# A change to a kernel

A Trainium2 kernel in raw Bass. Each change is traced through the code before it is run; then its result is given, and at the end why.

## The inputs

From the reference program:

~~~python
D_MODEL = 2048
BATCH = 1
SEQ = 256
DEPTH = 1
MIX_WIDTH = D_MODEL
SSM_WIDTH = MIX_WIDTH // 2
SSM_GROUP = 16
SSM_GROUPS = SSM_WIDTH // SSM_GROUP
SSM_STATE = 64
DT_MIN = 1e-3
DT_MAX = 1e-1
QK_NOPE_DIM = 128
QK_ROPE_DIM = 64
V_HEAD_DIM = 128
MLA_WIDTH = MIX_WIDTH - SSM_WIDTH
MLA_HEADS = MLA_WIDTH // V_HEAD_DIM
Q_LORA_RANK = D_MODEL // 4
KV_LORA_RANK = D_MODEL // 8
ROPE_THETA = 10000.0
Q_BLOCK = 128
IN_WIDTH = SSM_WIDTH + Q_LORA_RANK + KV_LORA_RANK + QK_ROPE_DIM
D_FF = ((8 * D_MODEL // 3 + 255) // 256) * 256
CONV_WIDTH = 3
RMS_EPS = 1e-6
_first_inputs = first_inputs
_narrow_inputs = first_inputs
CHUNK = 64
HEAD_DIM = 64
D_SSD = D_MODEL
D_RWKV = D_MODEL
D_MIX = D_SSD + D_RWKV
SSD_HEADS = D_SSD // HEAD_DIM
SSD_GROUPS = 4
SSD_HPG = SSD_HEADS // SSD_GROUPS
SSD_STATE = 128
CONV_WIDTH_2 = 4
D_XBC = D_SSD + 2 * SSD_GROUPS * SSD_STATE
RWKV_HEADS = D_RWKV // HEAD_DIM
DECAY_LORA = 96
AAA_LORA = 96
GATE_LORA = 256
GATED_NORM_EPS = 1e-5
def setup_inputs(seed=0):
    out = dict(first_inputs(seed))
    for name, value in second_inputs(seed + 1).items():
        if name != "x":
            out[name + "_2"] = value
    return out
def setup_inputs(seed=0):
    import zlib
    import numpy as np
    out = dict(_drawn_inputs(seed))
    spreads = {}
    factors = {}
    for name, (base, spread) in spreads.items():
        noise = np.random.default_rng([zlib.crc32(name.encode()), seed]).standard_normal(out[name].shape)
        drawn = base * np.exp(spread * noise) if base else spread * noise
        out[name] = __import__('jax').numpy.asarray(drawn.astype(out[name].dtype))
    for name, factor in factors.items():
        out[name] = (out[name] * factor).astype(out[name].dtype)
    return out
~~~

## The kernel

This version passes the check below. Parts that the changes do not touch are left out, as marked.

~~~python
import math
from contextlib import ExitStack
import numpy as np
import concourse.bass as bass
from concourse import mybir
F32 = mybir.dt.float32
F32R = mybir.dt.float32r
I32 = mybir.dt.int32
ALU = mybir.AluOpType
ACT = mybir.ActivationFunctionType
X = mybir.AxisListType.X
MUL, ADD, SUB, MAX, MIN = ALU.mult, ALU.add, ALU.subtract, ALU.max, ALU.min
T = 256
TH = 128
D = 2048
# ... lines 16 to 25 left out
NB = 4
# ... lines 27 to 67 left out
    def wait_ge(self, sem, value):
        if value > self.seen.get(sem.name, 0):
            self.seen[sem.name] = value
            self.e.wait_ge(sem, value)
# ... lines 72 to 80 left out
        self.reciprocal, self.tensor_reduce = e.reciprocal, e.tensor_reduce
# ... lines 82 to 124 left out
def timed(*items):
    n = 0
    for begin, g in items:
        while n < begin:
            n += 1
            yield
        for _ in g:
            n += 1
            yield
AFTER, PAIRS, ROUNDS = 25, 56, 20
def second_mixer(main, block, tail, after, *early):
    def heads(e):
        return timed(*((PAIRS + ROUNDS * b + 5 * e, chain(block(2 * b + e, 0), block(2 * b + e, 1))) for b in range(8)))
    tails = timed(*((PAIRS + ROUNDS * (i // 2 + 1) + 5 * (i % 2), tail(i)) for i in range(16)))
    afters = timed(*((AFTER + ROUNDS * b, after(b)) for b in range(8)))
    run(mix((main, 5), (heads(0), 1), (heads(1), 1), (tails, 1), (afters, 1), *((g, 1) for g in early)))
def first_mixer(main, pair, tables, output):
    pairs = [timed(*((6 * c + 3 * p, pair(c, p)) for c in range(8))) for p in range(2)]
# ... lines 143 to 148 stand in the diff
    norms = timed(*((36 + 3 * g, norm(g)) for g in range(4)))
    run(mix(*((g, 1) for g in more), (main, 1), (quads[0], 1), (quads[1], 1), (timed((3, turn)), 1), (norms, 1)))
def run(*gens):
# ... lines 152 to 165 left out
class Linear:
# ... lines 167 to 172 left out
        self.place = {}
# ... lines 174 to 189 left out
    def number(self, t):
        return self.n0 + t - self.t0
# ... lines 192 to 220 left out
    def __init__(self, count, chunks, weight, outs, n, eps, bank, late=False):
        self.chunks, self.weight, self.outs, self.n, self.eps, self.bank = chunks, weight, outs, n, eps, bank
        self.late = late
        self.id, self.q0, self.nk = len(count), sum(c.nk for c in count), len(chunks)
        self.x0 = sum(c.nk for c in count)
# ... lines 226 to 228 left out
def program(nc, d, out):
    with ExitStack() as ctx:
# ... lines 231 to 254 left out
        banks = [ctx.enter_context(nc.psum_tensor(f"bank{i}", [128, 512], F32))[:, :] for i in range(4)]
        b45 = ctx.enter_context(nc.psum_tensor("bank45", [128, 1024], F32))[:, :]
        banks += [b45[:, 0:512], b45[:, 512:1024]]
        b67 = ctx.enter_context(nc.psum_tensor("bank67", [128, 1024], F32))[:, :]
# ... lines 259 to 261 left out
        def signal(name):
            signals.append(Signal(ctx.enter_context(nc.semaphore(name))))
            return signals[-1]
        lin_pe = signal("lin_pe")
        hi_a, lo_v = signal("weight_hi_act"), signal("weight_lo_dve")
        norm_pe, norm_v, norm_a, norm_g = (signal(f"norm_{e}") for e in ("pe", "dve", "act", "pool"))
        ev_a, ev_v, res_v = signal("evacuated_act"), signal("evacuated_dve"), signal("residual_dve")
        once_v = signal("once_dve")
        s5_pe, s5_v, s5_a, s5_g = (signal(f"s5_{e}") for e in ("pe", "dve", "act", "pool"))
        mla_pe, mla_v, mla_a, mla_g = (signal(f"mla_{e}") for e in ("pe", "dve", "act", "pool"))
        glu_v, glu_a, glu_g = (signal(f"glu_{e}") for e in ("dve", "act", "pool"))
        sum_pe = signal("sum_pe")
        ffn_v, ffn_a, ffn_g = (signal(f"ffn_{e}") for e in ("dve", "act", "pool"))
        wkv_pe, wkv_v, wkv_a, wkv_g = (signal(f"wkv_{e}") for e in ("pe", "dve", "act", "pool"))
        dt_v, dt_a = signal("dt_dve"), signal("dt_act")
        ssd_pe, ssd_v, ssd_a, ssd_g = (signal(f"ssd_{e}") for e in ("pe", "dve", "act", "pool"))
        def landing(name):
            return ctx.enter_context(nc.semaphore(name))
        ld_cst, ld_vec = landing("ld_cst"), landing("ld_vec")
        ld_x = [landing(f"ld_x{i}") for i in range(4)]
        ld_c, ld_b = [landing("ld_cre"), landing("ld_cim")], [landing("ld_bre"), landing("ld_bim")]
        ld_bt = [landing("ld_btre"), landing("ld_btim")]
# ... lines 284 to 292 stand in the diff
            o, n = CST_AT[name]
            return cst[:, o + a:o + (n if b is None else b)]
        def W(name, i=0):
            o, n = VEC_AT[name]
            return vec[:, o + i:o + i + 1]
# ... lines 298 to 300 left out
        ident, ones, blk = C("ident"), C("ones"), C("blk")
# ... lines 302 to 304 left out
        ms, rr, rl = alloc(T), alloc(T), alloc(T)
# ... lines 306 to 374 left out
        rn4 = [alloc(2, 4) for _ in range(3)]
# ... lines 376 to 426 left out
        FOUR, TWO = (0, 1, 2, 3), (0, 1)
# ... lines 428 to 460 left out
        L_z = linear("w_z", 16, 16, TWO, lambda t: ssd_v["zs", t])
# ... lines 462 to 483 left out
        N_ssd = [Norm(norms, [z[:, 4 * g + i, :] for i in range(4)], ("ssd_norm_g_2", 4 * g),
# ... lines 485 to 487 left out
        N_last = Norm(norms, hchunks, ("norm_f_g_2", 0), hchunks, D, 1e-6, 7)
        def cut_of(N, i):
            return [norm_a["hi", N.x0 + i], (norm_g if N.on_pool(i) else norm_v)["lo", N.x0 + i]]
        def square_of(N, i):
            return xsq[:, i, :] if N is N_attn else (xb3 if N is N_two else sqb)[(N.q0 + i) % 2]
# ... lines 493 to 515 left out
        scale = float((128 + 64) ** -0.5)
        def tensor_program(pe):
            def linear(L, rhs, ready, *begin, free=(), done=None):
                for w in begin:
                    pe.wait_ge(*w)
                for what, t, kc, at_ in L.walk():
# ... lines 522 to 532 left out
                    elif what == "block":
                        j, w = at_
                        for r in ready(kc):
# ... lines 536 to 545 left out
                        if last or L.ends(t, kc):
                            m.then_inc(*lin_pe(*([("piece", j)] if L.ends(t, kc) else []),
                                               *([("tile", L.number(t))] if last else [])))
                    elif what == "done" and done:
                        done(t)
                    elif what == "step":
                        yield
# ... lines 553 to 558 stand in the diff
                for i in range(N.nk):
                    add_square(N, i)
            def add_total(N):
                pe.wait_ge(*(mla_g if N is N_mla else glu_g)["sum", 7])
                pe.matmul(banks[N.bank][:, 0:T], ones, total_of(N)[0], start=True, stop=True).then_inc(
                    *sum_pe((N.id,)))
            def squares(L, *Ns):
                return Lag(L, lambda t: None, lambda t: None, lambda t: [add_square(N, t) for N in Ns])
# ... lines 567 to 569 left out
            def first_squares():
                add_squares(N_attn)
# ... lines 572 to 636 left out
            def head(i):
                hd, hf = i // 2, i % 2
                n, b = 128 * (hf + 1), i % 4
                H = slice(hf * 128, hf * 128 + 128)
# ... lines 641 to 668 left out
            def mla():
# ... lines 670 to 672 left out
                pe.wait_ge(*norm_v["ms", N_q.id])
# ... lines 674 to 681 left out
                for hf in range(2):
                    for n in range(2):
# ... lines 684 to 686 left out
                        for k in range(2):
# ... lines 688 to 694 left out
                            if hf == 1 and n == 1:
                                m.then_inc(*lin_pe(("piece", j), *([("uv", hf, n)] if k else [])))
                            elif k:
                                m.then_inc(*lin_pe(("uv", hf, n)))
# ... lines 699 to 705 left out
            def spread(b, r):
                for hf in range(2):
                    for e in range(2):
                        m = pe.matmul(b[HALVES[e], hf * 128:hf * 128 + 128], r[:, hf, e:e + 1].broadcast_to([128, 64]),
                                      ident, start=True, stop=True)
                return m
            def prep(i):
# ... lines 713 to 740 left out
                spread(b, rn4[e]).then_inc(*wkv_pe(("rn", i)))
# ... lines 742 to 755 left out
            def block(i, hf):
# ... lines 757 to 767 left out
                pe.transpose(bA[:, 384:512], KK(i)[:, TS], ident).then_inc(*wkv_pe(("tk", i, hf)))
# ... lines 769 to 830 left out
            def tail(i):
# ... lines 832 to 849 left out
                spread(b2, rn4[2]).then_inc(*wkv_pe(("t4", i)))
# ... lines 851 to 880 left out
            def turn_dt():
# ... lines 882 to 885 left out
                for hf in range(2):
                    H = slice(hf * 128, hf * 128 + 128)
# ... lines 888 to 900 left out
            def turn_x(t0, t1):
                for t in range(t0, t1):
# ... lines 903 to 905 left out
                    for hf in range(2):
                        H = slice(hf * 128, hf * 128 + 128)
                        m = pe.transpose(b[:, H], xT[:, t, H], ident)
                    m.then_inc(*ssd_pe(("x", t)))
                    yield
            def quad(q):
                for i in (2 * q, 2 * q + 1):
# ... lines 913 to 915 left out
                    for e in range(2):
                        hd = 2 * i + e
                        m = pe.matmul(b[:, e * T:e * T + T], ident[96:128, 96 + hd:97 + hd].broadcast_to([32, 128]),
                                      cs_[96:128, :], start=True, stop=True)
                    m.then_inc(*ssd_pe(("sel", i)))
# ... lines 921 to 926 stand in the diff
                    pe.wait_ge(*ssd_v["xd", i])
                    if q:
                        pe.wait_ge(*ssd_v["s", i - 2])
# ... lines 930 to 932 left out
                    for e in range(2):
                        m = pe.matmul(yb[HALVES[e], 128:256], xd[:, 1, i * 128 + e * 64:i * 128 + e * 64 + 64],
                                      w[:, e, 256:384], start=False, stop=True)
# ... lines 936 to 942 stand in the diff
            for r in range(2):
                pe.wait_ge(ld_b[r], 16)
            before = chain(iter(range(1)),
# ... lines 946 to 949 left out
            run(linear(L_glu, nrhs, lambda kc: [glu_a["yhi", kc], glu_g["ylo", kc]],
                       free=[[res_v["mla", 14 + n]] for n in range(2)]))
# ... lines 952 to 966 left out
            second_mixer(main(), block, tail, after, iter(range(8)), last_squares(sums_),
                         timed((CLOSING, chain(turn_dt(), turn_cb(), turn_x(0, 13)))))
            gates = linear(L_z, nrhs, lambda kc: cut_of(N_two, kc), free=following(L_x[1], 7))
# ... lines 970 to 974 left out
            run(linear(L_outs, lambda kc: ysr[:, :, kc, :],
                       lambda kc: cut_of(N_ssd[kc // 4], kc % 4),
                       free=[[res_v["wkv", 12 + n]] for n in range(4)], done=sums_))
            for q in range(2):
                free = [[res_v["down2", 0, 12 + n] if q else res_v["ssd", 12 + n]] for n in range(4)]
                run(mix((linear(L_gu[q], nrhs, lambda kc: cut_of(N_ffn2, kc), free=free), 1),
                        (iter(()) if q else last_squares(sums_), 1)))
                if q:
                    sums_ = squares(L_down2[1], N_last)
# ... lines 984 to 989 stand in the diff
                while cuts[0] < min(j, len(weights.pieces)):
                    k = cuts[0]
                    cuts[0] += 1
                    v.wait_ge(*hi_a["hi", k])
                    v.tensor_tensor(lo_of(k), raw_of(k)[0], hi_of(k).bitcast(F32), SUB).then_inc(*lo_v(("lo", k)))
            def linear(L, done):
                for what, t, kc, at_ in L.walk():
                    if what == "piece" and L.step > 1:
                        cut_to(at_ + CUT)
                    elif what == "half" and L.step == 1:
                        cut_to(at_ + CUT - 1)
                    elif what == "done":
# ... lines 1002 to 1014 stand in the diff
                    if not isinstance(N.outs[i], tuple):
                        v.scalar_tensor_tensor(out=N.outs[i], in0=N.chunks[i], scalar=w, in1=rr, op0=MUL,
                                               op1=MUL).then_inc(*norm_v(("x", x)))
                        continue
                    if x >= 3:
                        v.wait_ge(*norm_a["hi", x - 3] if ("hi", x - 3) in norm_a.at else norm_v["x", x - 3])
                        v.wait_ge(*norm_g["lo", x - 3] if ("lo", x - 3) in norm_g.at else
                                  norm_v["lo" if ("lo", x - 3) in norm_v.at else "x", x - 3])
                    v.scalar_tensor_tensor(out=xb3[x % 3], in0=N.chunks[i], scalar=w, in1=rr, op0=MUL,
                                           op1=MUL).then_inc(*norm_v(("x", x)))
                    if not N.on_pool(i):
                        v.wait_ge(*norm_a["hi", x])
                        v.wait_ge(*norm_v.last)
                        v.tensor_tensor(N.outs[i][1], xb3[x % 3], N.outs[i][0].bitcast(F32), SUB).then_inc(
                            *norm_v(("lo", x)))
            def low(N):
                def lo(i):
                    v.wait_ge(*norm_a["hi", N.x0 + i])
# ... lines 1033 to 1036 left out
            def rate(N, *ready):
                for r in ready:
                    v.wait_ge(*r)
                v.wait_ge(*(sum_pe[N.id,] if N in (N_mla, N_ssm) else norm_pe["sq", N.q0 + N.nk - 1]))
                v.tensor_scalar(ms, banks[N.bank][:, 0:T], 1.0 / N.n, N.eps, MUL, ADD).then_inc(*norm_v(("ms", N.id)))
                v.wait_ge(*norm_v.last)
                v.reciprocal(rl, ms).then_inc(*norm_v(("rc", N.id)))
                yield
            def both_rates(*ready):
                for r in ready:
                    v.wait_ge(*r)
                v.wait_ge(*norm_pe["sq", N_two.q0 + 15])
                v.tensor_scalar(ms, banks[N_end.bank][:, 0:T], 1.0 / D, N_end.eps, MUL, ADD).then_inc(*norm_v())
                v.wait_ge(*norm_v.last)
                v.reciprocal(rr, ms).then_inc(*norm_v())
                v.wait_ge(*norm_v.last)
                v.scalar_tensor_tensor(out=rl, in0=banks[N_two.bank][:, 0:T], scalar=1.0 / D, in1=rr, op0=MUL,
                                       op1=MUL).then_inc(*norm_v())
                v.wait_ge(*norm_v.last)
                v.tensor_scalar(rl, rl, N_two.eps, None, ADD).then_inc(*norm_v())
                v.wait_ge(*norm_v.last)
                v.reciprocal(ms, rl).then_inc(*norm_v())
                v.wait_ge(*norm_v.last)
                v.tensor_tensor(rl, ms, rr, MUL).then_inc(*norm_v(("rc", N_two.id)))
# ... lines 1061 to 1063 left out
                v.wait_ge(*norm_a["rr", N_end.id])
                for i in range(16):
                    v.wait_ge(*norm_v["lo", N_two.x0 + i])
                    v.scalar_tensor_tensor(out=h[:, i, :], in0=h[:, i, :], scalar=W("final_norm_w", i), in1=rr, op0=MUL,
                                           op1=MUL).then_inc(*norm_v(("x", N_end.x0 + i)))
                    if i % 2:
                        yield
            def scaled(dst, bank, L, t, N, *name):
                v.wait_ge(*lin_pe["tile", L.number(t)])
                v.wait_ge(*norm_a["rr", N.id])
                v.tensor_tensor(dst, banks[bank][:, 0:T], rl, MUL).then_inc(*ev_v(name))
# ... lines 1075 to 1079 left out
            def residual(*key):
                def done(t):
                    L, n = key[-1], key[:-1]
                    v.wait_ge(*lin_pe["tile", L.number(t)])
                    v.wait_ge(*res_v.last)
                    bank = banks[L.banks[t % len(L.banks)]]
                    v.tensor_tensor(h[:, t, :], h[:, t, :], bank[:, 0:T], ADD).then_inc(*res_v())
                    v.wait_ge(*res_v.last)
                    v.tensor_tensor(h[:, t, :], h[:, t, :], bank[:, T:2 * T], ADD).then_inc(*res_v((*n, t)))
                return done
            def rated(N, *key):
                def done(t):
                    L, n = key[-1], key[:-1]
                    x = xb3[t % 2]
                    v.wait_ge(*lin_pe["tile", L.number(t)])
                    v.wait_ge(*norm_a["rr", N.id])
                    v.wait_ge(*res_v.last)
                    v.tensor_tensor(x, banks[L.banks[t % len(L.banks)]][:, 0:T], rl, MUL).then_inc(*res_v())
                    v.wait_ge(ld_x2[t // 8], 16)
                    v.wait_ge(*res_v.last)
                    v.tensor_tensor(h[:, t, :], h[:, t, :], x, ADD).then_inc(*res_v((*n, t)))
# ... lines 1101 to 1116 left out
            def s5_params():
# ... lines 1118 to 1136 left out
                v.reciprocal(k["den"], k["den"]).then_inc(*s5_v())
# ... lines 1138 to 1184 left out
            def s5_k0():
                yield
                v.wait_ge(*s5_pe["k0"])
                v.tensor_tensor(K0.rearrange("p c (q o) -> p c q o", q=4),
                                banks[4][:, 0:256].rearrange("p (c o) -> p c o", c=8).unsqueeze(2).broadcast_to(
                                    [128, 8, 4, 32]),
                                C("bm4").unsqueeze(1).unsqueeze(3).broadcast_to([128, 8, 4, 32]), MUL).then_inc(
# ... lines 1192 to 1366 left out
            def raw_shift(L, t, ps):
# ... lines 1368 to 1373 left out
                v.tensor_tensor(shp[x % 2], ps[:, 0:T], rl, MUL).then_inc(*wkv_v(("raw", x)))
# ... lines 1375 to 1384 left out
            def small(t):
                raw_shift(L_sm, t, bank_of(L_sm, t))
                if t == 0:
                    R = slice(96, 128)
                    v.wait_ge(*wkv_v.last)
                    v.tensor_scalar(scr[0][R, :], shp[0][R, :], W("dtb")[R, :], None, ADD).then_inc(*wkv_v(("dt",)))
# ... lines 1391 to 1395 left out
            def steps_dt():
# ... lines 1397 to 1409 left out
                v.reciprocal(w, w).then_inc(*dt_v())
# ... lines 1411 to 1435 left out
                v.tensor_tensor_scan(cs_[R, :], C("ones", 0, 1)[R, :].broadcast_to([32, T]), p, 0.0, MUL,
                                     ADD).then_inc(*dt_v(("cs",)))
# ... lines 1438 to 1445 left out
            def prep(i):
# ... lines 1447 to 1459 left out
                v.reciprocal(rn[:, :, 0:2], rn[:, :, 0:2]).then_inc(*wkv_v(("rn", i)))
# ... lines 1461 to 1490 left out
            def solve(b):
# ... lines 1492 to 1499 left out
                for e in range(2):
                    bk = banks[2 + e][:, :].rearrange("p (j t) -> p t j", j=4)
                    for c in range(4):
                        Q = slice(32 * c, 32 * c + 32)
                        v.tensor_tensor(XA[Q, :, e:8:2], bk[Q, 32 * c:32 * c + 32, :],
                                        s32[Q, :].unsqueeze(2).broadcast_to([32, 32, 4]), MUL).then_inc(
# ... lines 1506 to 1512 left out
            def block(i, hf):
# ... lines 1514 to 1524 left out
                v.tensor_tensor(mk.rearrange("p e a b -> p e (a b)"),
                                pair_.rearrange("p (e x) -> p e x", e=2)[:, :, 0:384],
                                m3.unsqueeze(1).broadcast_to([128, 2, 384]), MUL).then_inc(*wkv_v(("mk", i, hf)))
# ... lines 1528 to 1555 left out
            def tail(i):
# ... lines 1557 to 1572 left out
                v.reciprocal(rn, rn).then_inc(*wkv_v(("t4", i)))
# ... lines 1574 to 1579 left out
                v.tensor_scalar(s1, s1, W("rwkv_gn_w_2", i), W("rwkv_gn_b_2", i), MUL, ADD).then_inc(*wkv_v())
# ... lines 1581 to 1584 left out
            def gated(t):
                v.wait_ge(*lin_pe["tile", L_g2[t // 2].number(t // 2 * 2 + 1)])
                v.wait_ge(*wkv_v["out", t])
                v.tensor_tensor(VV(t), VV(t), bank_of(L_g2[t // 2], t), MUL).then_inc(*wkv_v(("gate", t)))
            def conv4(t):
                s, ps = cvb[t % 2], shp[t % 2]
                L = L_x[t >= 6] if t < 16 else L_bc
                v.wait_ge(*lin_pe["tile", L.number(t)])
# ... lines 1593 to 1598 left out
                v.tensor_tensor(ps, bank_of(L, t)[:, 0:T], rl, MUL).then_inc(*ssd_v(("raw", t)))
                v.wait_ge(*ssd_v.last)
                v.wait_ge(*ssd_a["id", t])
# ... lines 1602 to 1647 left out
            def quad(q):
# ... lines 1649 to 1662 left out
                for i in (2 * q, 2 * q + 1):
                    w = sw[i % 2]
                    v.wait_ge(*ssd_a["w", i])
                    v.wait_ge(*ssd_v["cb", i // 4])
                    v.tensor_tensor(w, w, cbm[:, i // 4, :].unsqueeze(1).broadcast_to([128, 2, 384]), MUL).then_inc(
# ... lines 1668 to 1673 stand in the diff
                                           in1=banks[4 + i % 2][:, 0:T], op0=MUL, op1=ADD).then_inc(*ssd_v(("s", i)))
                for i in (2 * q, 2 * q + 1):
                    v.wait_ge(*ssd_v["s", i])
# ... lines 1677 to 1679 left out
            def halves_of_y():
                for n in range(2):
                    for i in range(8 * n, 8 * n + 8, 2):
                        v.wait_ge(*ssd_a["vv", i])
                        v.tensor_tensor(vvr[:, 1, i, :], yl[:, i, :], vvr[:, 0, i, :].bitcast(F32), SUB).then_inc(
                            *ssd_v(("vv", i)))
                    yield
            def norm_ssd(g):
# ... lines 1688 to 1695 stand in the diff
            v.tensor_scalar(omm, vec[:, o0:o0 + 52], -1.0, 1.0, MUL, ADD).then_inc(*once_v(("omm",)))
            v.tensor_tensor(w12, WR("final_norm_w"), WR("norm1_g_2"), MUL).then_inc(*once_v(("w12",)))
            run(s5_params())
# ... lines 1699 to 1717 left out
            for q in range(2):
                up = Lag(L_up[q], sum_up, conv)
                run(mix((linear(L_up[q], up), 1), (iter(()) if q else rate(N_ffn, ev_v.last), 1)))
# ... lines 1721 to 1729 left out
            second_mixer(main(), block, tail, after, steps_dt(), both_rates(ffn_v.last),
                         timed((CLOSING, chain(turn_dt(), turn_cb(), turn_x(0, 13)))))
            def z_done(t):
                if t == 5:
                    for b in (6, 7):
                        v.wait_ge(st_y[b % 3], 16 * (b // 3 + 1))
# ... lines 1736 to 1745 stand in the diff
            for q in range(2):
                up = Lag(L_gu[q], sum_gate_up, gate_up)
# ... lines 1748 to 1754 stand in the diff
                while cuts[0] < min(j, len(weights.pieces)):
                    k = cuts[0]
                    cuts[0] += 1
                    src, landed = raw_of(k)
                    a.wait_ge(*landed)
                    if k >= CUT:
                        a.wait_ge(*lin_pe["piece", k - CUT])
                    a.activation(hi_of(k), src, ACT.Copy).then_inc(*hi_a(("hi", k)))
            def linear(L, done):
                for what, t, kc, at_ in L.walk():
                    if what == "piece":
# ... lines 1766 to 1770 left out
            def square(N, i, *ready):
                q = N.q0 + i
                for r in ready:
                    a.wait_ge(*r)
                if N is N_two:
                    if i >= 2:
                        a.wait_ge(*norm_pe["sq", q - 2])
                    a.activation(square_of(N, i), N.chunks[i], ACT.Square, scale=W("final_norm_w", i)).then_inc(
                        *norm_a(("sq", q)))
                    return
                a.wait_ge(*(glu_v["y2", 7] if N is N_ffn and i < 2 else norm_pe["sq", q - 2]))
                a.activation(square_of(N, i), N.chunks[i], ACT.Square).then_inc(*norm_a(("sq", q)))
            def high(N, i):
                a.activation(N.outs[i][0], N.chunks[i], ACT.Copy, scale=weight_of(N, i)).then_inc(
                    *norm_a(("hi", N.x0 + i)))
            def rate(N):
                a.wait_ge(*norm_v["rc", N.id])
                a.activation(rl, rl, ACT.Sqrt).then_inc(*norm_a(("rr", N.id)))
                yield
            def norm(N):
                a.wait_ge(*norm_v["rc", N.id])
                a.activation(rr, rr, ACT.Sqrt).then_inc(*norm_a(("rr", N.id)))
                for i in range(N.nk):
                    if isinstance(N.outs[i], tuple):
                        a.wait_ge(*norm_v["x", N.x0 + i])
                        a.activation(N.outs[i][0], xb3[(N.x0 + i) % 3], ACT.Copy).then_inc(*norm_a(("hi", N.x0 + i)))
            def copy_out(dst, bank, L, t, *name):
                a.wait_ge(*lin_pe["tile", L.number(t)])
                a.activation(dst, banks[bank][:, 0:T], ACT.Copy).then_inc(*ev_a(name))
            def s5_params():
# ... lines 1801 to 1806 left out
                a.activation(k["sh"], k["r"], ACT.Sin, scale=0.5).then_inc(*s5_a(("phi", "half")))
            def s5_ab():
                for _ in range(5):
                    yield
                for r in range(2):
                    for n in range(2):
                        a.wait_ge(*s5_pe["abT", r, n])
                        a.activation(Bw1[r][:, 4 * n:4 * n + 4, :].rearrange("p a b -> p (a b)"),
                                     banks[4 + 2 * r + n][:, :], ACT.Copy).then_inc(*s5_a(("abT", r, n)))
# ... lines 1816 to 1822 left out
            def s5_tables(c):
# ... lines 1824 to 1827 left out
                for q, low_ in zip(tabs[c % 2], (low_cs, low_sn)):
                    a.activation(q[:, :, 0:16], low_[:, NB * c:NB * c + NB, :], ACT.Copy).then_inc(
                        *s5_a(*([("low", c)] if low_ is low_sn else [])))
                yield
                for lv in (5, 6):
# ... lines 1833 to 1836 left out
                    for e in range(NB):
                        a.activation(tmpA[:, e, 0:n], tabs[c % 2][1][:, e, 0:n], ACT.Copy,
                                     scale=pws[:, lv + 1, NB * c + e:NB * c + e + 1]).then_inc(
                            *s5_a(*([("ta", c, lv)] if e == NB - 1 else [])))
                    yield
            def angles():
# ... lines 1843 to 1845 left out
                a.activation(ash, ar_, ACT.Sin, scale=0.5).then_inc(*mla_a(("rope", "half")))
                yield
            def head(i):
# ... lines 1849 to 1859 left out
                a.activation(dg4[i % 4], ident, ACT.Copy, scale=s4[:, 3:4]).then_inc(*mla_a(("dg", i)))
# ... lines 1861 to 1865 left out
                a.activation(sb_[:, 0:n], banks[b][:, 0:n], ACT.Copy).then_inc(*mla_a(("pT", i)))
                yield
                a.wait_ge(*mla_pe["o", i])
                a.activation(o[:, hd, hf * 128:(hf + 1) * 128], banks[b][:, 0:128], ACT.Copy).then_inc(
                    *mla_a(("o", i)))
            def mla():
                a.wait_ge(*lin_pe["tile", L_kpe.number(0)])
# ... lines 1873 to 1884 left out
                for hf in range(2):
                    for n in range(2):
                        a.wait_ge(*lin_pe["uv", hf, n])
                        a.activation(vt[:, hf, n * 512:(n + 1) * 512], banks[n][:, :], ACT.Copy).then_inc(
                            *ev_a(("v", hf, n)))
                    yield
            def mla_out():
# ... lines 1892 to 1896 left out
                a.wait_ge(*norm_v["lo", N_mla.x0 + 7])
                a.wait_ge(*norm_a.last)
                a.wait_ge(*mla_g["sum", 7])
                a.dma_start(h[:, 8:16, :], d["xT"][:, 8:16, :]).then_inc(ld_x2[1], 16)
                yield from rate(N_mla)
                def cut_y(t):
                    if t < 14 and t % 2:
                        a.wait_ge(*s5_a["y", t // 2])
                        a.activation(hnr[:, 0, t // 2, :], y[:, t // 2, :], ACT.Copy).then_inc(*glu_a(("yhi", t // 2)))
                yield from linear(L_out, cut_y)
            def squaring(L, *key):
                Ns, key = key[0], key[1:]
# ... lines 1909 to 1914 stand in the diff
            def half_up(t):
                a.wait_ge(*lin_pe["tile", L_up[t // 44].number(t)])
                if t >= 4:
                    a.wait_ge(*ffn_v["cv", t - 4])
                a.activation(sums[t % 4], banks[t % 4][:, T:2 * T], ACT.Copy).then_inc(*ffn_a(("half", t)))
            def conv(t):
# ... lines 1921 to 1926 left out
                a.activation(s, sums[t % 4], ACT.Identity, bias=W("ffn_conv_b", j + 44 * val),
                             scale=W("cw2", j + 44 * val)).then_inc(*ffn_a(("id", t)))
            def gated_conv(t):
# ... lines 1930 to 1934 left out
                else:
                    a.wait_ge(*ffn_g["mul", j])
                    a.activation(far[:, 0, j % 22, :], s, ACT.Copy).then_inc(*ffn_a(("hi", j)))
            def half_gate_up(t):
                a.wait_ge(*lin_pe["tile", L_gu[t // 44].number(t)])
                if t >= 4:
                    a.wait_ge(*(ffn_v["gu", t - 4] if t % 2 else ffn_a["gu", t - 4]))
                a.activation(sums2[t % 4], banks[t % 4][:, T:2 * T], ACT.Copy).then_inc(*ffn_a(("half2", t)))
# ... lines 1943 to 1950 left out
            def gate_up(t):
                j = t // 2
                if t % 2:
                    a.wait_ge(*ffn_v["gu", t])
                    if j == 22:
                        a.wait_ge(*lin_pe["tile", L_down2[0].number(15)])
                    a.activation(far[:, 0, j % 22, :], cvs2[j % 4], ACT.Copy).then_inc(*ffn_a(("hi2", j)))
            shifts = [0]
            def shift(dst, col, R, *ready):
# ... lines 1960 to 1968 left out
                a.activation(dst, src, ACT.Copy, scale=omm[R, col:col + 1]).then_inc(*wkv_a(("sh", x)))
            def small(t):
# ... lines 1971 to 1979 left out
                elif t > 1:
# ... lines 1981 to 1983 left out
                    a.activation(gdr[:, 0, t - 2, :], scr[5], ACT.Copy).then_inc(*wkv_a(("gd", t - 2)))
            def steps_dt():
# ... lines 1986 to 1992 left out
                a.activation(sm2[R, :], W("alog")[R, :], ACT.Exp).then_inc(*dt_a(("alog",)))
# ... lines 1994 to 2001 left out
            def prep(i):
# ... lines 2003 to 2007 left out
                a.activation(s4, KK(i), ACT.Square, scale=W("rwkv_k_k_2", i)).then_inc(*wkv_a(("kk", i)))
                yield
                a.wait_ge(*wkv_pe["wa", i])
                a.activation(s1, b[:, 0:T], ACT.Sigmoid, bias=W("rwkv_w0_2", i)).then_inc(*wkv_a(("w", i)))
                a.activation(s2, b[:, T:2 * T], ACT.Sigmoid, bias=W("rwkv_a0_2", i)).then_inc(*wkv_a(("a", i)))
                yield
                a.wait_ge(*wkv_v["cum", i])
                a.activation(pb[:, :, 1:33], s3.rearrange("p (a b) -> p a b", b=32), ACT.Exp,
                             scale=-math.exp(-0.5)).then_inc(*wkv_a())
                yield
                a.wait_ge(*wkv_a.last)
                a.activation(s3, s3, ACT.Exp, scale=math.exp(-0.5)).then_inc(*wkv_a(("pi", i)))
                yield
                a.wait_ge(*wkv_v["rn", i])
                a.activation(rn[:, :, 0:2], rn[:, :, 0:2], ACT.Sqrt).then_inc(*wkv_a(("rn", i)))
# ... lines 2023 to 2025 left out
                a.activation(s4, s2, ACT.Identity, bias=omka[:, i:i + 1], scale=W("rwkv_k_a_2", i)).then_inc(
# ... lines 2027 to 2032 left out
            def block(i, hf):
# ... lines 2034 to 2039 left out
                a.activation(tk[:, TA:, :].rearrange("p a b -> p (a b)"), bA, ACT.Copy).then_inc(*wkv_a(("tk", i, hf)))
# ... lines 2041 to 2043 left out
                for c in range(4):
                    Q = slice(32 * c, 32 * c + 32)
                    a.activation(bkx[e_][Q, :, c, :], tk[Q, TB:, :], ACT.Copy).then_inc(
# ... lines 2047 to 2049 left out
                a.activation(tk[:, TZ, :], bB[:, 0:128], ACT.Copy).then_inc(*wkv_a(("az", i, hf)))
                yield
                a.wait_ge(*wkv_pe["wu", i, hf])
                a.activation(wu[e_], bA[:, 0:256], ACT.Copy).then_inc(*wkv_a(("wu", i, hf)))
# ... lines 2054 to 2056 left out
                for c in range(4):
                    R, sn = HALVES[1], sbd[2 * e_ + (c + 1) % 2]
                    if c == 3:
# ... lines 2060 to 2062 left out
                        a.activation(ybs[e_][:, TS], bA[:, 0:128], ACT.Copy).then_inc(*wkv_a(("y", i, hf)))
                    a.wait_ge(*wkv_pe["s", i, hf, c])
                    a.activation(sn[R, R], bB[R, R], ACT.Copy, scale=PL[R, i, hf * 4 + c:hf * 4 + c + 1]).then_inc(
                        *wkv_a(("s", i, hf, c)))
                    yield
            def tail(i):
# ... lines 2069 to 2073 left out
                a.activation(rn4[2][:, :, 0:2], rn4[2][:, :, 0:2], ACT.Sqrt).then_inc(*wkv_a(("t4", i)))
# ... lines 2075 to 2081 left out
            def conv4(L, dst):
                def done(t):
                    s = cvb[t % 2]
                    a.wait_ge(*ssd_v["raw", t])
                    a.activation(s, shp[t % 2], ACT.Identity, bias=W("ssd_conv_b_2", t),
                                 scale=W("dw3", t)).then_inc(*ssd_a(("id", t)))
# ... lines 2088 to 2125 left out
                        a.activation(z[:, i, :], z[:, i, :], ACT.Silu).then_inc(*ssd_a(("z", i)))
            def load_y():
                for b in (5, 6, 7):
                    a.wait_ge(st_y[b % 3], 16 * (b // 3 + 1))
# ... lines 2130 to 2153 stand in the diff
            for i in range(16):
                a.wait_ge(ld_x[i // 4], 16)
                high(N_attn, i)
            cut_to(CUT - 1)
            run(mix((linear(L_in, lambda t: None), 1), (chain(rate(N_attn), s5_ab()), 1)))
# ... lines 2159 to 2162 left out
            a.activation(hnr[:, 0, 7, :], y[:, 7, :], ACT.Copy).then_inc(*glu_a(("yhi", 7)))
            def glu(t):
                a.wait_ge(*lin_pe["tile", L_glu.number(t)])
                if t >= 2:
                    a.wait_ge(*glu_v["y2", t - 2])
                a.activation(sqb[t % 2], banks[t % 4][:, 0:T], ACT.Sigmoid, bias=W("ssm_b_glu", t)).then_inc(
# ... lines 2169 to 2179 left out
            for q in range(2):
                if q:
                    a.wait_ge(*lin_pe["tile", L_down[0].number(15)])
                up = Lag(L_up[q], half_up, conv, gated_conv)
                run(mix((linear(L_up[q], up), 1), (iter(()) if q else rate(N_ffn), 1)))
# ... lines 2185 to 2188 left out
            def both_rates():
                a.wait_ge(*norm_v["rc", N_two.id])
                a.activation(rl, rl, ACT.Sqrt).then_inc(*norm_a(("rr", N_two.id)))
                a.activation(rr, rr, ACT.Sqrt).then_inc(*norm_a(("rr", N_end.id)))
                for _ in range(12):
                    yield
                a.wait_ge(*norm_v["x", N_end.x0 + 15])
                a.dma_start(d["hsave"], h).then_inc(st_h, 16)
                for _ in range(8):
                    yield
                a.wait_ge(st_h, 16)
                a.dma_start(w2s[0:96, :], d["w2"]).then_inc(ld_w2, 16)
# ... lines 2201 to 2207 stand in the diff
            for q in range(2):
                up = Lag(L_gu[q], half_gate_up, gate, gate_up)
                run(mix((linear(L_gu[q], up), 1), (iter(()) if q else rate(N_ffn2), 1)))
                up.tail()
# ... lines 2212 to 2218 stand in the diff
                    if what == "done" and done:
                        done(t)
                    elif what == "step":
                        yield
            def norm(N):
                for i in range(N.nk):
                    if isinstance(N.outs[i], tuple) and N.on_pool(i):
                        x = N.x0 + i
                        g.wait_ge(*norm_a["hi", x])
                        g.tensor_tensor(N.outs[i][1], xb3[x % 3], N.outs[i][0].bitcast(F32), SUB).then_inc(
                            *norm_g(("lo", x)))
            def s5_params():
# ... lines 2231 to 2233 left out
                zr, nr, ni, are, aim = (k[n].unsqueeze(2).broadcast_to([128, 32, 32])
# ... lines 2235 to 2239 left out
                g.wait_ge(*norm_pe["sq", N_attn.q0 + 15])
# ... lines 2241 to 2298 left out
            def mla():
                g.wait_ge(*lin_pe["tile", L_kpe.number(0)])
# ... lines 2301 to 2308 left out
            def sum_squares(sig, N, i):
                total, sq = total_of(N)
                g.tensor_tensor(sq if i else total, N.chunks[i], N.chunks[i], MUL).then_inc(*sig())
                g.wait_ge(*sig.last)
                if i:
                    g.tensor_tensor(total, total, sq, ADD).then_inc(*sig(("sum", i)))
# ... lines 2315 to 2349 left out
            def solve(b):
# ... lines 2351 to 2356 left out
                for r in range(31):
# ... lines 2358 to 2360 left out
                    g.tensor_tensor(prod, XB[:, r + 1:32, r:r + 1].broadcast_to([128, n, r + 1]),
                                    XX[:, r:r + 1, 0:r + 1].broadcast_to([128, n, r + 1]), MUL).then_inc(*wkv_g())
# ... lines 2363 to 2367 left out
            def main():
                yield from linear(L_sm, small)
                for b in range(8):
                    if b == 0:
                        g.wait_ge(*norm_v["lo", N_two.x0 + 15])
                        for q in (XA, *gt, *bkx, *sbd):
                            g.memset(q, 0.0).then_inc(*wkv_g(*([("zero",)] if q is sbd[-1] else [])))
# ... lines 2375 to 2393 left out
            for i in range(16):
                g.wait_ge(ld_x[i // 4], 16)
                g.tensor_tensor(xsq[:, i, :], h[:, i, :], h[:, i, :], MUL).then_inc(*norm_g(("sq", N_attn.q0 + i)))
# ... lines 2397 to 2411 left out
            g.wait_ge(ld_y, 16)
# ... lines 2413 to 2415 left out
                    *ssd_g(("vv", i)))
            for k in range(4):
                norm(N_ssd[k])
# ... lines 2419 to 2424 stand in the diff
                r = i % RAW
                if i >= RAW:
                    s.wait_ge(*hi_a["hi", weights.ends[i - RAW]])
# ... lines 2428 to 2441 left out
            s.wait_ge(*norm_v["lo", N_attn.x0 + 15])
            s.wait_ge(*norm_g["sq", N_attn.q0 + 15])
            for r in range(2):
                s.dma_start(bT[r], d[("btre", "btim")[r]]).then_inc(ld_bt[r], 16)
# ... lines 2446 to 2452 stand in the diff
        vector_program(Vector(Idle()))
        scalar_program(Scalar(Idle()))
        pool_program(Pool(Idle()))
# ... lines 2456 to 2509 left out
    K, N = w.shape
# ... lines 2511 to 2614 left out
~~~

## The check

Each version is built for the chip and then run in the instruction-level simulator with its race detector on. The run must end, and the outputs must be finite and agree with the reference within bounds. A version can fail by a data race, a semaphore race, a deadlock, NaN or inf, wrong values, a read of memory that it has not written, or a refusal by the build. The simulator fills memory that was never written with NaN and refuses most reads of bytes that still belong to an earlier tile. The race detector takes semaphore waits and drains, with what follows from them, as order. Queue order serves between TensorE's matmuls and transposes, except in the row-tile case below; on another engine it does not order a compute instruction's write after an earlier compute instruction's read, whatever the distance. It also counts as data races, when nothing orders them, two engines on one PSUM bank and 32-partition quadrant, reads included; two matmuls from different row tiles of one tiling mode into one bank and quadrant; and two Pool instructions in which different Q7 cores both read or both write the same 16 partitions, the cores being counted from each operand's start partition. A wait on an engine's compute instruction covers its earlier compute instructions. Most reads of SBUF or PSUM bytes last written under another tensor's name are refused, padding included.

## Change 1, to the kernel above

~~~diff
--- before.py
+++ after.py
@@ -143,6 +143,7 @@
     ahead = timed(*((6 * c + 1, tables(c + 1)) for c in range(7)))
     outs = timed(*((6 * c + 9, output(c)) for c in range(8)))
     run(mix((main, 1), (pairs[0], 1), (pairs[1], 1), (ahead, 1), (outs, 1)))
+SHARED = (1, 3, 6, 9, 11, 13)
 CLOSING = PAIRS + 8 * ROUNDS + 12
 def last_mixer(main, quad, turn, norm, *more):
     quads = [timed(*((8 * j + 4 * p, quad(2 * j + p)) for j in range(4))) for p in range(2)]
@@ -284,9 +285,11 @@
         ld_raw = [landing(f"ld_raw{i}") for i in range(RAW)]
         ld_pos, ld_w2, ld_a2 = landing("ld_pos"), landing("ld_w2"), landing("ld_a2")
         ld_x2 = [landing(f"ld_x_again{n}") for n in range(2)]
-        st_h, ld_h, ld_y = landing("st_h"), landing("ld_h"), landing("ld_y")
+        st_h, ld_y = landing("st_h"), landing("ld_y")
+        ld_h = [landing(f"ld_h{n}") for n in range(4)]
         st_y = [landing(f"st_y{i}") for i in range(3)]
         st_out = landing("st_out")
+        last_pe, last_a = signal("last_pe"), signal("last_act")
         cst = alloc(NCST)
         vec = alloc(NVEC)
         def C(name, a=0, b=None):
@@ -553,6 +556,12 @@
             def add_square(N, i):
                 q = N.q0 + i
                 pe.wait_ge(*(norm_g if N is N_attn else norm_a)["sq", q])
+                if N is N_last:
+                    for hf in range(2):
+                        m = pe.matmul(banks[6 + hf][:, 0:1], square_of(N, i)[:, hf * 128:hf * 128 + 128],
+                                      ones[:, 0:1], start=i == 0, stop=i == N.nk - 1)
+                    m.then_inc(*norm_pe(("sq", q)))
+                    return
                 pe.matmul(banks[N.bank][:, 0:T], ones, square_of(N, i), start=i == 0,
                           stop=i == N.nk - 1).then_inc(*norm_pe(("sq", q)))
             def add_squares(N):
@@ -921,6 +930,7 @@
                 yield
                 yield
                 yield
+                yield
                 for i in (2 * q, 2 * q + 1):
                     yb, w = banks[4 + i % 2], sw[i % 2]
                     pe.wait_ge(*ssd_v["w", i])
@@ -936,7 +946,11 @@
                     m.then_inc(*ssd_pe(("y", i)))
                 yield
             def norm_ssd(g):
-                add_squares(N_ssd[g])
+                yield
+                for n in range(2):
+                    for i in range(2):
+                        add_square(N_ssd[g], 2 * n + i)
+                    yield
                 yield
             pe.wait_ge(ld_cst, 16)
             run(mix((linear(L_in, nrhs, lambda kc: cut_of(N_attn, kc)), 1), (chain(first_squares(), s5_setup()), 1)))
@@ -984,6 +998,11 @@
                 run(linear(L_down2[q], frhs, lambda kc: [ffn_a["hi2", kc], ffn_g["lo2", kc]],
                            free=[[L_gu[q].freed(44 * q + 40 + n)] for n in range(4)], done=sums_ if q else None))
             run(last_squares(sums_))
+            pe.wait_ge(*norm_a["rr", N_last.id])
+            for hf in range(2):
+                m = pe.matmul(banks[6][:, hf * 128:hf * 128 + 128], rn4[0][:, 0, hf:hf + 1].broadcast_to([128, 128]),
+                              ident, start=True, stop=True)
+            m.then_inc(*last_pe(("rate",)))
         def vector_program(v):
             cuts, turned = [0], set()
             def cut_to(j):
@@ -1002,13 +1021,15 @@
                         done(t)
                     elif what == "step":
                         yield
-            def norm(N, *ready):
-                for r in ready:
-                    v.wait_ge(*r)
+            def norm(N):
+                norm_rate(N)
+                norm_outs(N)
+            def norm_rate(N):
                 v.wait_ge(*norm_pe["sq", N.q0 + N.nk - 1])
                 v.tensor_scalar(ms, banks[N.bank][:, 0:T], 1.0 / N.n, N.eps, MUL, ADD).then_inc(*norm_v(("ms", N.id)))
                 v.wait_ge(*norm_v.last)
                 v.reciprocal(rr, ms).then_inc(*norm_v(("rc", N.id)))
+            def norm_outs(N):
                 v.wait_ge(*norm_a["rr", N.id])
                 for i in range(N.nk):
                     x, w = N.x0 + i, W(N.weight[0], N.weight[1] + i)
@@ -1668,6 +1689,7 @@
                         *ssd_v(("w", i)))
                 yield
                 yield
+                yield
                 for i in (2 * q, 2 * q + 1):
                     v.wait_ge(*ssd_pe["y", i])
                     v.scalar_tensor_tensor(out=sw2[i % 2], in0=xT[:, i, :], scalar=W("dskip", i),
@@ -1688,8 +1710,11 @@
                 if g == 0:
                     v.wait_ge(*ssd_g["vv", 15])
                     v.wait_ge(*ssd_v.last)
-                norm(N_ssd[g])
-                yield
+                yield
+                yield
+                norm_rate(N_ssd[g])
+                yield
+                norm_outs(N_ssd[g])
             v.wait_ge(ld_cst, 16)
             v.wait_ge(ld_vec, 16)
             o0 = VEC_AT["mu_r"][0]
@@ -1736,10 +1761,10 @@
                 v.wait_ge(*lin_pe["tile", L_z.number(t)])
                 v.tensor_tensor(z[:, t, :], banks[t % 2][:, 0:T], rl, MUL).then_inc(*ssd_v(("zs", t)))
             def sum_done(t):
-                v.wait_ge(ld_h, 16)
+                v.wait_ge(ld_h[t // 4], 16)
                 residual("wkv", L_outr)(t)
             last_mixer(chain(linear(L_z, z_done), linear(L_outr, sum_done)), quad, turn_x(13, 16), norm_ssd,
-                       timed((32, halves_of_y())))
+                       timed((31, halves_of_y())))
             out = Lag(L_outs, residual("ssd", L_outs), lambda t: None, low(N_ffn2))
             run(linear(L_outs, out))
             out.tail()
@@ -1748,7 +1773,16 @@
                 run(mix((linear(L_gu[q], up), 1), (iter(()) if q else rate(N_ffn2, ssd_v.last), 1)))
                 up.tail()
                 run(linear(L_down2[q], residual("down2", q, L_down2[q])))
-            norm(N_last, res_v.last)
+            b6, r2 = banks[6][:, 0:T], rn4[0][:, 0, 0:2]
+            v.wait_ge(*norm_pe["sq", N_last.q0 + 15])
+            v.tensor_scalar(r2, b67[:, 0:1024:512], 1.0 / D, N_last.eps, MUL, ADD).then_inc(*norm_v(("ms", N_last.id)))
+            v.wait_ge(*norm_v.last)
+            v.reciprocal(r2, r2).then_inc(*norm_v(("rc", N_last.id)))
+            v.wait_ge(*last_pe["rate"])
+            for i in range(16):
+                if i not in SHARED:
+                    v.scalar_tensor_tensor(out=h[:, i, :], in0=h[:, i, :], scalar=W("norm_f_g_2", i), in1=b6, op0=MUL,
+                                           op1=MUL).then_inc(*norm_v(("x", N_last.x0 + i)))
         def scalar_program(a):
             cuts = [0]
             def cut_to(j):
@@ -1909,6 +1943,10 @@
                 def chunk(t):
                     for N in Ns:
                         square(N, t, res_v[(*key, t)])
+                    if Ns[0] is N_last and t in SHARED:
+                        a.wait_ge(*norm_a.last)
+                        a.activation(h[:, t, :], h[:, t, :], ACT.Copy, scale=W("norm_f_g_2", t)).then_inc(
+                            *last_a(("w", t)))
                     if Ns[-1].late:
                         high(Ns[-1], t)
                 return Lag(L, lambda t: None, chunk)
@@ -2130,24 +2168,27 @@
                 a.dma_start(yl, d["ysave"]).then_inc(ld_y, 16)
                 yield
             def halves_of_y():
-                a.wait_ge(*lin_pe["tile", L_z.number(15)])
                 a.wait_ge(ld_y, 16)
                 for n in range(2):
+                    a.wait_ge(*lin_pe["piece", L_z.place[15, 8 * n + 7][0]])
                     for i in range(8 * n, 8 * n + 8):
                         a.activation(vvr[:, 0, i, :], yl[:, i, :], ACT.Copy).then_inc(*ssd_a(("vv", i)))
                     yield
-            def load_h():
-                a.wait_ge(*ssd_v["s", 15])
-                a.dma_start(h, d["hsave"]).then_inc(ld_h, 16)
+            def load_h(n):
+                H = slice(4 * n, 4 * n + 4)
+                a.wait_ge(*ssd_v["s", 4 * n + 3])
+                a.dma_start(h[:, H, :], d["hsave"][:, H, :]).then_inc(ld_h[n], 16)
                 yield
             def norm_ssd(g):
                 if g == 0:
                     a.wait_ge(*ssd_v["vv", 14])
                     a.wait_ge(*ssd_g["vv", 15])
-                for i in range(4):
-                    square(N_ssd[g], i, ssd_v["y", 4 * g + i])
+                for n in range(2):
+                    for i in (2 * n, 2 * n + 1):
+                        square(N_ssd[g], i, ssd_v["y", 4 * g + i])
+                    yield
+                yield
                 norm(N_ssd[g])
-                yield
             a.wait_ge(ld_cst, 16)
             a.wait_ge(ld_vec, 16)
             s5_params()
@@ -2201,7 +2242,7 @@
                 a.dma_start(a2s[0:96, :], d["a2"]).then_inc(ld_a2, 16)
             second_mixer(main(), block, tail, after, steps_dt(), both_rates())
             last_mixer(chain(linear(L_z, z_done), linear(L_outr, lambda t: None)), quad, iter(range(3)), norm_ssd,
-                       timed((6, load_y()), (32, halves_of_y())), timed((33, load_h())))
+                       timed((6, load_y()), (31, halves_of_y())), timed(*((8 * n + 10, load_h(n)) for n in range(4))))
             chunks = squaring(L_outs, (N_ffn2,), "ssd")
             run(linear(L_outs, chunks))
             chunks.tail()
@@ -2212,7 +2253,11 @@
                 chunks = squaring(L_down2[q], (N_last,), "down2", 1) if q else lambda t: None
                 run(linear(L_down2[q], chunks))
             chunks.tail()
-            norm(N_last)
+            r2 = rn4[0][:, 0, 0:2]
+            a.wait_ge(*norm_v["rc", N_last.id])
+            a.activation(r2, r2, ACT.Sqrt).then_inc(*norm_a(("rr", N_last.id)))
+            a.wait_ge(*last_pe["rate"])
+            a.activation(rl, banks[6][:, 0:T], ACT.Copy).then_inc(*last_a(("rate",)))
         def pool_program(g):
             def linear(L, done=None):
                 for what, t, kc, at_ in L.walk():
@@ -2419,6 +2464,10 @@
             for q in range(2):
                 run(linear(L_gu[q], gate_up))
                 run(linear(L_down2[q]))
+            g.wait_ge(*last_a["rate"])
+            for i in SHARED:
+                g.wait_ge(*last_a["w", i])
+                g.tensor_tensor(h[:, i, :], h[:, i, :], rl, MUL).then_inc(*norm_g(("x", N_last.x0 + i)))
         def sync_program(s):
             def load(i):
                 src, n = weights.loads[i]
@@ -2446,7 +2495,8 @@
             for i in range(RAW, len(weights.loads)):
                 load(i)
             for i in range(0, 16, 4):
-                s.wait_ge(*norm_v["x", N_last.x0 + i + 3])
+                for k in range(i, i + 4):
+                    s.wait_ge(*(norm_g if k in SHARED else norm_v)["x", N_last.x0 + k])
                 s.dma_start(out[:, i:i + 4, :], h[:, i:i + 4, :]).then_inc(st_out, 16)
             s.wait_ge(st_out, 64)
         tensor_program(Tensor(Idle()))
~~~

### Trace

1. The hunks in order.
- H1: `SHARED = (1, 3, 6, 9, 11, 13)`.
- H2: `ld_h` becomes four semaphores; new signals `last_pe`, `last_a`.
- H3: `add_square` for `N_last` writes column 0 of `banks[6]` and `banks[7]`.
- H4: one more `yield` in the PE `quad`.
- H5: PE `norm_ssd` is split by yields.
- H6: PE broadcasts `rn4[0][:, 0, hf]` into `banks[6][:, 0:256]` and raises `last_pe["rate"]`.
- H7: DVE `norm` splits into `norm_rate` and `norm_outs`; `ready` is dropped.
- H8: one more `yield` in the DVE `quad`.
- H9: DVE `norm_ssd` is split.
- H10: `sum_done` waits on `ld_h[t // 4]`; DVE `halves_of_y` moves from 32 to 31.
- H11: the DVE ending reads `b67[:, 0:1024:512]` into `r2`, then ten ops read `b6 = banks[6][:, 0:T]`.
- H12: ACT scales `h[:, t, :]` in place for t in `SHARED`.
- H13: ACT `halves_of_y` waits on pieces; `load_h(n)` loads four chunks; `norm_ssd` is split.
- H14: ACT timing of these.
- H15: ACT takes Sqrt of `r2`, then copies `banks[6][:, 0:T]` to `rl`.
- H16: Pool multiplies the shared chunks by `rl`.
- H17: SP waits per chunk before each store.

2. H3. For i = 0, hf = 0 and 1, the stationary operand is `square_of(N_last, 0)[:, 0:128]` or `[:, 128:256]`, each [128, 128], and the moving operand is `ones[:, 0:1]`. The output is [128, 1]: one partial sum per token. Can one group's `start` clear the other's bits? hf = 0 uses bank 6 and hf = 1 uses bank 7. `b67` is declared, but the line that appends its halves to `banks` is left out. With two banks, the groups are independent. Trips i = 1 to 15 accumulate, and `norm_pe["sq", q]` rides on the second matmul, which covers the first in PE queue order. `N_last.bank` was 7, so bank 6 is a new use. The bank list of `L_down2[1]` and the last earlier reader of bank 6 are left out.

3. H11, first part. `b67[:, 0:1024:512]` names columns 0 and 512, shape [128, 2], which are the two sums of step 2. It waits on `norm_pe["sq", N_last.q0 + 15]`. `r2` is `rn4[0][:, 0, 0:2]`, also [128, 2], and it is written here before any new read. `reciprocal` follows `v.wait_ge(*norm_v.last)`. ACT waits on `norm_v["rc", N_last.id]` before its Sqrt. The chain is ordered by waits throughout.

4. H6. PE waits on `norm_a["rr", N_last.id]`, which follows the DVE read of `b67` through `rc`, so overwriting bank 6 is ordered after that read. The product gives out[m, n] = r[n], the rate of token hf·128 + n on every partition. The second `start=True` clears bits only; the data of columns 0:128 stays and nothing accumulates later. The values are as intended.

5. H11 second part against H15. DVE runs `v.wait_ge(*last_pe["rate"])` and then, for i = 0, 2, 4, 5, 7, 8, 10, 12, 14, 15, a `scalar_tensor_tensor` with `in1=b6`: bank 6, columns 0:256, partitions 0 to 127. ACT runs `a.wait_ge(*last_pe["rate"])` and then `a.activation(rl, banks[6][:, 0:T], ACT.Copy)`: the same bank, columns and four quadrants. Does anything order the two readers? DVE's waits in this block are `norm_pe["sq"]`, `norm_v.last` and `last_pe["rate"]`; it never waits on `last_a["rate"]`. ACT's waits are `norm_v["rc"]` and `last_pe["rate"]`. The `rc` increment precedes the i = 0 op on DVE, so it covers none of the ten reads. What DVE inherits from ACT through PE ends at the Sqrt, which precedes the copy. Both engines are released by one increment. The Trainium skill, "PSUM — Partial Sum Buffer", states that a ScalarE read and a VectorE read on one bank and quadrant collide even though both only read. The check counts that pair as a data race. This race exists on every schedule.

6. H7 and H11, the dropped `res_v.last`. Does DVE's write of `h[:, 15, :]` still follow the last residual add? ACT's `square` waits on `res_v["down2", 1, t]`, PE waits on `norm_a["sq", q]`, and DVE waits on `norm_pe["sq", N_last.q0 + 15]`. That chain covers all residual writes and ACT's reads of `h`.

7. H12. For t = 1, the Square reads `h[:, 1, :]`, then `a.wait_ge(*norm_a.last)` stands before the in-place Copy, so the write follows the read. The residual write was waited on in `square`. The Square saw the unscaled value, and the weight is applied once, since DVE skips these chunks.

8. H15 and H16, `rl`. ACT overwrites `rl`; its earlier DVE readers, in the gate-up stage, precede the residual adds on DVE, and a wait on `rc` follows a `norm_pe` chain past `res_v["down2", 1, 15]`. `rl` and `rr` readers on DVE's own queue are covered by `norm_v["rc"]`, as a wait on an engine's compute instruction covers its earlier compute instructions. Pool waits on `last_a["rate"]` and `last_a["w", i]`, and both operands are SBUF, start at partition 0 and span 128 partitions, so each Q7 core keeps its own partitions across the six ops.

9. H17. For i = 0 SP waits on DVE for k = 0, 2 and Pool for k = 1, 3; for i = 12 on DVE for 12, 14, 15 and Pool for 13. Every name is raised in H11 or H16. `st_out` still reaches 4 × 16 = 64.

10. H2, H10, H13: `load_h`. n = 0 waits on `ssd_v["s", 3]` at round 10, n = 3 on `ssd_v["s", 15]` at round 34. Each DMA has its own semaphore and a wait for 16. Quad q starts at 8·(q//2) + 4·(q%2), so quad 1, which raises s3, starts at round 4, and quad 7 at round 28; each load stands six rounds later. The wait suggests that `xT` shares bytes with `h`. PE's transposes of `xT[:, 13:16]` come before later `y` matmuls that `s15` follows. The allocation of `xT` is left out.

11. H13: `halves_of_y`. `lin_pe["piece", j]` is raised where `L.ends(t, kc)` holds. The pieces of tile 15 at kc = 7 and 15 bound PE's reads of `nrhs` chunks 0 to 7 and 8 to 15. The contents of `place` and the overlay of `vvr` are left out. DVE and ACT both move to round 31.

12. H4, H5, H8, H9, H13: yields in `quad` and `norm_ssd`. ACT squares 0, 1 in round 0, squares 2, 3 in round 1 after `norm_pe["sq", q - 2]`, and `norm` in round 3. PE adds in rounds 1 and 2. DVE runs `norm_rate` in round 2 and `norm_outs` in round 3. Within this chain each wait points at work of the same or an earlier round on another engine, except ACT's round-1 squares, which wait on PE's round-1 adds that need only ACT's round 0. No cycle shows in the printed lines. The interleaving with `linear` depends on `mix`, which is left out.

13. Weighing. The one fault shown by printed lines is step 5: DVE's `in1=b6` reads and ACT's copy of `banks[6][:, 0:T]` share a bank and all quadrants with no wait between them. It is certain once the ending is reached. An earlier deadlock, race or refusal from the retimed mixer or the left-out lines is possible but not shown. The forecast is a data race, a PSUM bank conflict on bank 6.

Verdict before the run: it fails with a data race (chance of passing: 4 in 100).

### Result

The version failed with a data race.

~~~text
PsumBankConflict: PSUM bank conflict (core 0): Activation READ(bank67) and the earlier DVE READ(bank67) both use PSUM bank 6, partitions 0-31, and nothing orders them: the earlier instruction is DVE instruction #3443 and engine Activation is only synchronized with DVE instructions through #3433.
Prior Instruction I-28894 : DVE TensorScalarPtr out=[dt.float32@m8_56_set+3840:[[4096, 128], [1, 256]]] in=[dt.float32@m8_56_set+3840:[[4096, 128], [1, 256]], dt.float32@m7_55_set+785:[[900, 128], [1, 1]], dt.float32@bank67_set:[[1024, 128], [1, 256]]] op0=AluOpType.mult reverse0=False op1=AluOpType.mult reverse1=False apply_transpose=False is_tensor_scalar_addr=False is_scalar_tensor_tensor=True is_tensor_tensor_scan=False negate_second_output=False  update:S[norm_dve]++1
Current Instruction I-34122 : ACT Activation wait:S[last_pe]>=1 out=[dt.float32@m17_65_set:[[256, 128], [1, 256]]] in=[dt.float32@bank67_set:[[1024, 128], [1, 256]], 0, 1, 0] func=ActivationFunctionType.Copy  update:S[last_act]++1
~~~

## Trying a fix

Step 5 found this: Activation's bank67 read I-34122, after last_pe>=1, against DVE's #3443 (I-28894) on bank 6; Activation is synchronized with DVE only through #3433. One reader must wait. DVE waiting on last_a["rate"] orders all ten reads behind one copy.

~~~diff
--- before.py
+++ after.py
@@ -1779,5 +1779,5 @@
             v.wait_ge(*norm_v.last)
             v.reciprocal(r2, r2).then_inc(*norm_v(("rc", N_last.id)))
-            v.wait_ge(*last_pe["rate"])
+            v.wait_ge(*last_a["rate"])
             for i in range(16):
                 if i not in SHARED:
~~~

ACT raises last_a["rate"] when its copy of bank 6 has completed, and that copy follows last_pe["rate"], so DVE still reads after PE's writes. No cycle arises: the copy needs only rc, which DVE raises before the new wait, and PE's broadcast. Pool reads rl in SBUF only. The remaining risk is a fault in the ending's last operations or a wrong value, which the first stop hid; the traced waits and arithmetic there hold. Chance of passing: 90 in 100.

The patched version passed the check.

The pass confirms that the wait cures the fault: no two reads of bank 6 stay unordered. It tests no other timings; the patched version was not run on a chip. The patch gives up the overlap of ACT's copy with DVE's ten ops. "One reader must wait" is too strong: a bank of its own for each reader would also do. The same slip shows at no other printed place of the change.

## Why change 1 failed

The rule is in the check and in the Trainium skill, "PSUM — Partial Sum Buffer": two engines on one bank and quadrant collide, read against read included. Before the change DVE was the one reader of the sums, and ACT's `norm(N_last)` read only SBUF.

A chip would likely be harmed too (not run): one increment releases both readers, and that page reports status 1004 and wrong data for overlapping reads.

The trace in hindsight. Step 5 decided it and named the pair that the message reports.

One phrase is false. Step 12 says "except ACT's round-1 squares", but they wait on PE's round-1 adds, the same round, so they are no exception; the conclusion of no cycle stands.

Steps 2, 10, 11 and 12 rested on left-out lines. The message settles one doubt of step 2: the first half of `bank67` is bank 6. The patched version keeps the lines of steps 2, 3, 4, 6, 7 and 9 to 12 unchanged, so the doubts about earlier readers of bank 6, `load_h`, `halves_of_y` and the retimed yields close in the simulator, not on the chip. The trace named no second fault.

To carry over. When a change hands one PSUM result to both VectorE and ScalarE, check whether the two reads share a bank and quadrant. A common wait on the producing matmul does not order the readers against each other.
